# A change to a kernel

A Trainium2 kernel in raw Bass. Each change is traced through the code before it is run; then its result is given, and at the end why.

## The inputs

From the reference program:

~~~python
D_MODEL = 1024
BATCH = 1
SEQ = 512
DEPTH = 1
D_RNN = 1024
N_RNN_BLOCKS = 8
RNN_BLOCK = D_RNN // N_RNN_BLOCKS
CONV_WIDTH = 4
LRU_C = 8.0
HEAD_DIM = 64
N_Q_HEADS = 16
N_KV_HEADS = 4
Q_PER_KV = N_Q_HEADS // N_KV_HEADS
D_ATTN = N_Q_HEADS * HEAD_DIM
D_KV = N_KV_HEADS * HEAD_DIM
WINDOW = 128
BLOCK = 128
ROPE_DIM = HEAD_DIM // 4
ROPE_THETA = 500000.0
NORM_EPS = 1e-6
OFF_RNN_X = 0
OFF_RNN_G = OFF_RNN_X + D_RNN
OFF_Q = OFF_RNN_G + D_RNN
OFF_K = OFF_Q + D_ATTN
OFF_V = OFF_K + D_KV
OFF_ATTN_G = OFF_V + D_KV
OFF_MERGE_R = OFF_ATTN_G + D_ATTN
OFF_MERGE_A = OFF_MERGE_R + D_MODEL
D_IN = OFF_MERGE_A + D_MODEL
DEPTH_2 = 2
N_MIXERS = 2
N_HEADS = 16
GROUP = N_HEADS // N_KV_HEADS
IDX_HEADS = 8
IDX_DIM = 64
TOPK_MAX = 256
Q_BLOCK = 128
ROPE_THETA_2 = 10000.0
CONV_WIDTH_2 = 3
FFN_HIDDEN = int(math.ceil(8 * D_MODEL / 3 / 256) * 256)
N_A = (DEPTH_2 + 1) // 2
N_B = DEPTH_2 // 2
Q_COLS = N_HEADS * HEAD_DIM
K_COLS = N_KV_HEADS * HEAD_DIM
KI_COLS = IDX_DIM
def setup_inputs(seed=0):
    out = dict(first_inputs(seed))
    for name, value in second_inputs(seed + 1).items():
        if name != "x":
            out[name + "_2"] = value
    return out
def setup_inputs(seed=0):
    import zlib
    import numpy as np
    out = dict(_drawn_inputs(seed))
    spreads = {}
    factors = {'norm_g': 7.012,
     'conv_b': 3.225,
     'lru_b_a': 8.0,
     'lru_b_x': 8.0,
     'attn_sinks': 8.0,
     'norm1_g_2': 4.044,
     'norm2_g_2': 6.439,
     'attn_q_norm_g_2': 8.0,
     'attn_k_norm_g_2': 8.0,
     'idx_k_ln_g_2': 8.0,
     'idx_k_ln_b_2': 8.0}
    for name, (base, spread) in spreads.items():
        noise = np.random.default_rng([zlib.crc32(name.encode()), seed]).standard_normal(out[name].shape)
        drawn = base * np.exp(spread * noise) if base else spread * noise
        out[name] = __import__('jax').numpy.asarray(drawn.astype(out[name].dtype))
    for name, factor in factors.items():
        out[name] = (out[name] * factor).astype(out[name].dtype)
    return out
~~~

## The kernel

This version passes the check below. Parts that the changes do not touch are left out, as marked.

~~~python
from contextlib import ExitStack, contextmanager
import math
import numpy as np
import concourse.bass as bass
from concourse import mybir
F32 = mybir.dt.float32
F32R = mybir.dt.float32r
I32 = mybir.dt.int32
ACT = mybir.ActivationFunctionType
ALU = mybir.AluOpType
AXX = mybir.AxisListType.X
P = 128
S = 512
KC = 8
NB = S // P
BIG = KC * S
HD = 64
NKV = 4
TILE = KC * P
HALF = TILE // 2
# ... lines 21 to 46 left out
        at, n = CST[name]
# ... lines 48 to 64 left out
def first_rope_tables():
    half = 8
# ... lines 67 to 73 left out
def stream_plan():
# ... lines 75 to 77 left out
    ga, gr, mr = 28, 8, 36
    plan += [("w_in", ga), ("w_in", ga + 1)]
    for pair in FILL:
# ... lines 81 to 105 left out
FILL = [[("gr", 0), ("gr", 1)], [("gr", 2), ("gr", 3)], [("ga", 2), ("ga", 3)], [("gr", 4), ("gr", 5)],
# ... lines 107 to 112 left out
T_AO2 = T_QKV2 + 17
T_FFN0 = T_AO2 + 8
T_CONV = T_FFN0 + 2 * FFN_CHUNKS + 24
T_CONVB = T_CONV + 16
T_CO = T_CONVB + 8
T_FFN1 = T_CO + 8
# ... lines 119 to 124 left out
class Tile:
    def __init__(self, t0, i=0):
        self.t0, self.i = t0, i
        self.n = i * 4 + t0
        self.slot = t0 % 4
        self.turn = i + t0 // 4
        self.bank = t0 % 2
        self.uses = i * 2 + t0 // 2
    def next(self):
        return Tile(self.t0 + 1, self.i)
class Tally:
    def __init__(self, sem):
        self.sem, self.n = sem, 0
    def up(self, instruction, by=1):
# ... lines 139 to 156 left out
def build(nc, x, stream, ada, crow, lru_w, prm, cst, rope1, pos, out):
    with ExitStack() as ctx:
        base = (nc.sbuf_base + 31) // 32 * 32
        cursor = [base]
        def at(name, cols, where=None, dt=F32):
            if where is None:
                where = cursor[0]
                cursor[0] += (cols * 4 + 31) // 32 * 32
            return nc.alloc_sbuf_tensor_at(name, [P, cols], dt, offset=where)
        unit = [base + k * BIG * 4 for k in range(8)]
        cursor[0] = base + 8 * BIG * 4
        X = at("X", BIG, unit[0])
        H_hi = at("H_hi", BIG, unit[1], F32R)
        H_lo = at("H_lo", BIG, unit[2], F32R)
        U = at("U", BIG, unit[3])
        MG = at("MG", BIG, unit[3])
        MG_hi = at("MG_hi", BIG, unit[3], F32R)
        R = at("R", BIG, unit[4])
        YR_hi = at("YR_hi", BIG, unit[4], F32R)
        MG_lo = at("MG_lo", BIG, unit[4], F32R)
        Q = at("Q", BIG, unit[5])
        YA_hi = at("YA_hi", BIG, unit[5], F32R)
        I = at("I", BIG, unit[6])
# ... lines 180 to 192 left out
        A_hi = [at("A0_hi", BIG, unit[3], F32R), at("A1_hi", BIG, unit[5], F32R)]
# ... lines 194 to 198 left out
        W_hi = at("W_hi", 4 * HALF, dt=F32R)
        W_lo = at("W_lo", 4 * HALF, dt=F32R)
        KD = at("KD", NKV * S)
        V = at("V", NB * 2 * P)
        AW = at("AW", 4 * ADA_W)
        CROW = at("CROW", ADA_W)
        CS = at("CS", CST_COLS)
        PR = at("PR", PRM_COLS)
        MOD = at("MOD", 2 * 48)
# ... lines 208 to 213 stand in the diff
        PT1 = at("PT1", 2 * S, roped)
        sb1 = cursor[0]
        SB1 = at("SB1", 2 * 4 * 2 * P)
        KI = at("KI", S, sb1)
        WIS = at("WIS", S, sb1 + S * 4)
        WI = at("WI", NB * 8, sb1 + S * 8)
        XC = at("XC", S, sb1 + S * 12)
        SQ = at("SQ", 2 * S, unit[7] + S * 24)
# ... lines 222 to 224 left out
        SS = at("SS", S, unit[7] + S * 20)
# ... lines 226 to 232 left out
        G1 = at("G1", 2 * S)
        y2 = cursor[0]
        Y2 = at("Y2", 2 * S)
# ... lines 236 to 242 left out
        ps = [ctx.enter_context(nc.psum_tensor(f"bank{b}", [P, S], F32)) for b in range(8)]
        def sem(name):
            return ctx.enter_context(nc.semaphore(name))
# ... lines 246 to 251 left out
        hi_done, lo_done, used = sem("hi_done"), sem("lo_done"), sem("used")
        bank_free = [sem("bank_free0"), sem("bank_free1")]
# ... lines 254 to 256 left out
        prm_done = sem("prm_done")
        x_new, sq_done, ss_step = sem("x_new"), sem("sq_done"), sem("ss_step")
        var_done, root_done, rinv_done = sem("var_done"), sem("root_done"), sem("rinv_done")
        stat_mm, t1_done, h_hi_done, h_lo_done = sem("stat_mm"), sem("t1_done"), sem("h_hi_done"), sem("h_lo_done")
# ... lines 261 to 267 stand in the diff
        qraw, rot_mm, rope_done, v_done = sem("qraw"), sem("rot_mm"), sem("rope_done"), sem("v_done")
        x1_zero, half_in = sem("x1_zero"), [sem(f"half_in{k}") for k in range(3)]
        head_in, head_sq = sem("head_in"), sem("head_sq")
        ki_raw, ki_centred, ki_copy, ki_sq = sem("ki_raw"), sem("ki_centred"), sem("ki_copy"), sem("ki_sq")
# ... lines 272 to 280 left out
        fn_done, prod_done, a_hi_done, a_lo_done = sem("fn_done"), sem("prod_done"), sem("a_hi_done"), sem("a_lo_done")
# ... lines 282 to 294 left out
        def ch(t, j, n=S):
            return t[:, ds(j * S, n)]
        SPN = COL[:, 0:8]
        def gcol(layer, which, j):
            return COL[:, ds(j + (24 + 16 * layer + 8 * which), 1)]
        def mod(layer, m, j):
            return MOD[:, ds(j + (48 * layer + 8 * m), 1)]
# ... lines 302 to 314 left out
        def _(sp):
            def raw(tile, waits=True):
# ... lines 317 to 320 left out
            def ada_load(a_static, a, waits=True):
                if waits:
                    sp.wait_ge(ada_used, a - 3)
                slot = a_static % 4
# ... lines 325 to 382 left out
            for j in range(KC):
                sp.wait_ge(x_final, j + 1)
                sp.dma_start(out[:, j * S:(j + 1) * S], ch(X, j)).then_inc(out_done, 16)
            sp.wait_ge(out_done, 16 * KC)
        @block.tensor
        def _(pe):
            def linear(tile, hi, lo, chunks=KC, first=None, between=None, own=True):
                dst = ps[tile.bank][:]
                free = tile.uses if own else tile.uses - 1
                if not (isinstance(free, int) and free == 0):
                    pe.wait_ge(bank_free[tile.bank], free)
                for half in range(2):
                    sl = (2 * tile.slot + half) % 4
                    pe.wait_ge(lo_done, tile.n * 2 + (half + 1))
                    ks = range(4 * half, min(4 * half + 4, chunks))
                    for k in ks:
                        if first is not None:
                            pe.wait_ge(*first(k))
                        c = sl * HALF + (k % 4) * P
                        wh, wl = W_hi[:, c:c + P], W_lo[:, c:c + P]
                        pe.matmul(dst, wh, ch(hi, k), start=(k == 0), stop=False)
                        pe.matmul(dst, wh, ch(lo, k), start=False, stop=False)
                        mm = pe.matmul(dst, wl, ch(hi, k), start=False, stop=(k == chunks - 1))
                        if k == ks[-1]:
                            mm.then_inc(used, 1)
                        if between is not None:
                            between(k)
            def values(tile, between=None):
                nxt = tile.next()
                pe.wait_ge(bank_free[tile.bank], tile.uses)
                pe.wait_ge(bank_free[nxt.bank], nxt.uses)
                hi2, lo2 = (t[:, :].rearrange("p (t c) -> p t c", t=2) for t in (W_hi, W_lo))
                for k in range(KC):
                    if k % 4 == 0:
                        pe.wait_ge(lo_done, nxt.n * 2 + (k // 4 + 1))
                    c = (k // 4) * HALF + (k % 4) * P
                    wh, wl = hi2[:, :, c:c + P], lo2[:, :, c:c + P]
                    for n in range(NB):
                        dst = ps[n // 2][:, (n % 2) * 256:(n % 2 + 1) * 256].rearrange("p (t c) -> p t c", t=2)
                        hh, hl = (t[:, k * S + n * P:k * S + (n + 1) * P] for t in (H_hi, H_lo))
                        pe.matmul(dst, hh, wh, start=(k == 0 and n % 2 == 0), stop=False, skip_group_check=True)
                        pe.matmul(dst, hh, wl, start=False, stop=False, skip_group_check=True)
                        mm = pe.matmul(dst, hl, wh, start=False, stop=(k == KC - 1), skip_group_check=True)
                    if k % 4 == 3:
# ... lines 427 to 436 stand in the diff
                    pe.wait_ge(h_hi_done, 8 * idx + k + 1)
                    at = [((2 * tile.slot + k // 4) % 4) * HALF + (k % 4) * P for tile in (a, b)]
                    for dst, c in zip((ps[bank], ps[b.bank]), at):
                        pe.matmul(dst[:], W_hi[:, c:c + P], ch(H_hi, k), start=(k == 0), stop=False)
                        pe.matmul(dst[:], W_lo[:, c:c + P], ch(H_hi, k), start=False, stop=False)
                    pe.wait_ge(h_lo_done, 8 * idx + k + 1)
                    mm = pe.matmul(ps[bank][:], W_hi[:, at[0]:at[0] + P], ch(H_lo, k), start=False, stop=(k == 7))
                    if k % 4 == 3:
                        mm.then_inc(used, 1)
                    mm = pe.matmul(ps[b.bank][:], W_hi[:, at[1]:at[1] + P], ch(H_lo, k), start=False, stop=(k == 7))
                mm.then_inc(used, 2)
            def square_sums(z, parts, last, need=None):
                pe.wait_ge(*(need or ((sq_done, 8 * z + 8) if last else (ss_step, 8 * z + 8 - len(parts)))))
                for i, squares in enumerate(parts):
                    for n in range(NB):
                        c = 4 * i + n
                        mm = pe.matmul(ps[4][:, c:c + 1], squares[:, n * P:(n + 1) * P], cs("sel_all"),
                                       start=(c == 0 and not last), stop=(last and n == NB - 1), skip_group_check=True)
                if last:
                    mm.then_inc(stat_mm, 1)
            def stat_rows(at_col, bank):
                for n in range(NB):
                    mm = pe.transpose(ps[bank][:, n * P:(n + 1) * P],
                                      VC[:, at_col + n:at_col + n + 1].to_broadcast([P, P]), cs("ident"))
                return mm
            def busy(n, tile):
                if tile is None:
                    pe.wait_ge(ones_done, 1)
                    w, moving = MG_hi[:, 0:P], MG_hi[:, 0:S]
                else:
                    pe.wait_ge(lo_done, tile.n * 2 + 1)
                    at = 2 * tile.slot % 4 * HALF
                    w, moving = W_hi[:, at:at + P], W_hi[:, at:at + S]
                for _ in range(n):
                    pe.matmul(ps[7][:], w, moving, start=True, stop=True)
            def busy_heads(n):
                pe.wait_ge(lo_done, T_AO2 * 2 + 1)
                at = 2 * (T_AO2 % 4) % 4 * HALF
                for _ in range(n):
# ... lines 476 to 481 stand in the diff
                square_sums(z, (ch(SQ, 1),), True, need)
                busy(4, tile)
                pe.wait_ge(rinv_done, z + 1)
                stat_rows((z % 2) * 24 + 16, 2).then_inc(stat_mm, 1)
                busy(5, tile)
            def gates(i):
# ... lines 488 to 491 left out
                else:
                    pe.wait_ge(lru_in, 16)
                    pe.wait_ge(u_raw, 2)
                pe.matmul(ps[3][:], LW[:, j * P:(j + 1) * P], ch(U, j), start=True, stop=True)
                pe.matmul(ps[4][:], LW[:, (KC + j) * P:(KC + j + 1) * P], ch(U, j),
                          start=True, stop=True).then_inc(gate_mm, 1)
            def qk(s, heads=range(4)):
                g, n, keys = STEPS[s]
                w = len(keys) * P
                for h in heads:
                    m = 4 * (s - 16) + h
                    half, chunk = h % 2, 2 * g + h // 2
# ... lines 504 to 513 left out
                    mm = pe.matmul(dst, Q[rows, chunk * S + n * P:chunk * S + (n + 1) * P],
                                   KD[rows, k0:k0 + w],
                                   start=True, stop=True)
                    mm.then_inc(qk_mm, 1)
            def spread(s):
# ... lines 519 to 521 left out
                for h in range(4):
                    odd, c = h % 2, (s % 2) * 24 + 16 + h
                    mm = pe.matmul(ps[6][odd * HD:(odd + 1) * HD, (2 + h // 2) * P:(3 + h // 2) * P],
                                   SM[:, c:c + 1].to_broadcast([P, HD]), cs("ident"), start=True, stop=True)
                mm.then_inc(spread_mm, 1)
            def turn_probs(s):
# ... lines 528 to 539 left out
                for c in range(len(keys)):
# ... lines 541 to 544 left out
                    for h in range(4):
                        src = (s % 2) * 4 * width + h * w + c * P
                        to = (h % 2 * 2 + h // 2) * P
                        mm = pe.transpose(ps[banks[c]][:, to:to + P], SB[:, src:src + P], cs("ident"))
                    mm.then_inc(pt_mm, 1)
            def pv(s):
# ... lines 551 to 558 left out
                for c, kb in enumerate(keys):
# ... lines 560 to 564 left out
                    for odd in range(2):
                        mm = pe.matmul(ps[6][odd * HD:(odd + 1) * HD, 0:2 * P], V[:, at_col:at_col + HD],
# ... lines 567 to 569 left out
            def first_sums():
                pe.wait_ge(consts_in, 16)
                pe.wait_ge(ss_step, 7)
                for n in range(NB):
                    mm = pe.matmul(ps[4][:, n:n + 1], SS[:, n * P:(n + 1) * P], cs("sel_all"), start=True, stop=True)
                mm.then_inc(stat_mm, 1)
            def raw_chunk(tile, dst, k):
# ... lines 577 to 579 left out
                wh, wl = W_hi[:, c:c + P], W_lo[:, c:c + P]
# ... lines 581 to 584 left out
                mm = pe.matmul(dst[:], wh, ch(YR_lo, k), start=False, stop=(k == KC - 1))
# ... lines 586 to 665 left out
            def head_columns(squares, at_col, bank):
                for n in range(NB):
                    mm = pe.matmul(ps[bank][:, at_col + 2 * n:at_col + 2 * n + 2], squares[:, n * P:(n + 1) * P],
                                   cs("sel_head"), start=True, stop=True)
                return mm
            def head_rows(i):
                pe.wait_ge(krinv, i + 1)
                pe.wait_ge(krow_used, i)
                for n in range(NB):
                    for k in range(2):
                        c = 24 * i + 8 + 2 * n + k
                        mm = pe.matmul(ps[2][k * 64:(k + 1) * 64, n * P:(n + 1) * P],
# ... lines 678 to 683 left out
            def index(n, k):
# ... lines 685 to 692 left out
                for h in (2 * chunk, 2 * chunk + 1):
# ... lines 694 to 698 left out
                    mm = pe.matmul(ps[(5, 7)[h % 2]][:, at_col:at_col + w],
# ... lines 700 to 703 left out
            def in_qi1(k):
                if k == 3:
# ... lines 706 to 708 left out
                    for n in range(NB):
                        mm = pe.transpose(ps[5][:, n * 8:(n + 1) * 8], WIS[64:72, n * P:(n + 1) * P],
# ... lines 711 to 785 left out
            pe.wait_ge(bank_free[0], Tile(T_AO2 + T_AO2 % 2).uses)
            pe.wait_ge(bank_free[1], Tile(T_AO2 + 1 - T_AO2 % 2).uses)
# ... lines 788 to 805 left out
                    qk(s + 2)
            pv(31)
            pe.wait_ge(pt_out, PT_OUT(32))
            pe.wait_ge(pt_dve, 8)
# ... lines 810 to 822 stand in the diff
                else:
                    body(0, first)
                if sums is not None:
                    body(1, None, sums)
# ... lines 827 to 830 left out
            def ffn(t_first, layer, idx, pairs0):
                for kind, t0, bodies, _ in ffn_parts(t_first, layer):
                    if kind[0] == "gu":
                        segment(t0, bodies, H_hi, H_lo, pair=idx if kind[1] == 0 else None)
                    else:
                        g = kind[1]
                        need = pairs0 + sum(FFN_GROUPS[:g])
                        segment(t0, bodies, A_hi[g % 2], A_lo[g % 2], FFN_GROUPS[g],
                                first=lambda k, need=need: (a_lo_done, need + k + 1),
                                sums=4 if layer == 0 and g == 2 else None)
            ffn(T_FFN0, 0, 2, 16)
            norm_stat(4, Tile(T_CONV))
# ... lines 843 to 849 stand in the diff
            def split_hi(tile, halves=range(2), fn=ACT.Copy):
                act.wait_ge(raw_in[tile.slot], tile.turn * 16 + 16)
                for half in halves:
                    sl = (2 * tile.slot + half) % 4
                    if not (isinstance(tile.n, int) and 2 * tile.n + half < 4):
                        act.wait_ge(used, tile.n * 2 + (half - 3))
                    c = tile.slot * TILE + half * HALF
                    act.activation(W_hi[:, sl * HALF:(sl + 1) * HALF], RAW[:, c:c + HALF], fn).then_inc(hi_done, 1)
            def ready(tile):
                act.wait_ge(used, tile.n * 2 + 2)
            def square(k, c, source=X):
                if not (isinstance(c, int) and c < 2):
                    act.wait_ge(ss_step, c - 1)
                act.activation(ch(SQ, k % 2 if isinstance(k, int) else 0), ch(source, k), ACT.Square).then_inc(sq_done, 1)
            def root(z, w):
# ... lines 865 to 872 stand in the diff
                    if shift is None:
                        ins = act.copy(ch(H_hi, k), ch(G1, k % 2))
                    else:
                        ins = act.activation(ch(H_hi, k), ch(G1, k % 2), ACT.Identity, bias=shift(k))
                    ins.then_inc(h_hi_done, 1)
            def gate_fn(tile, fn, p, dst=None):
                ready(tile)
                if not (isinstance(p, int) and p < 2):
                    act.wait_ge(prod_done, p - 1)
                par = p % 2 if isinstance(p, int) else dst
                act.activation(ch(G1, par), ps[tile.bank][:], fn).then_inc(fn_done, 1)
            def product_hi(dst, p, par):
                act.wait_ge(prod_done, p + 1)
                act.copy(dst, ch(Y2, par)).then_inc(a_hi_done, 1)
# ... lines 887 to 889 left out
            act.activation(VK[:, 0:1], MG_hi[:, 0:1].bitcast(F32), ACT.Sqrt)
            split_hi(Tile(0))
            for k in range(KC):
                if k % 2 == 0:
                    act.wait_ge(x_in[k // 2], 16)
                act.activation(ch(YA_hi, k), ch(X, k), ACT.Copy, scale=pr("norm_g", k)).then_inc(raw_hi_done, 1)
                act.activation(ch(R, k), ch(X, k), ACT.Square).then_inc(sq_done, 1)
# ... lines 897 to 901 left out
            for k in range(KC):
# ... lines 903 to 907 left out
                act.copy(ch(H_hi, k), ch(G1, k % 2)).then_inc(h_hi_done, 1)
            act.copy(SS[:, :], ps[2][:]).then_inc(rows_out, 1)
            def gates_out(i):
                j = U_ORDER[i]
                act.wait_ge(gate_mm, i + 1)
                act.activation(ch(R, j), ps[3][:], ACT.Sigmoid, bias=pr("b_a", j)).then_inc(gate_out, 1)
                act.activation(ch(I, j), ps[4][:], ACT.Sigmoid, bias=pr("b_x", j)).then_inc(gate_out, 1)
            def u_out(t):
# ... lines 916 to 919 left out
                act.activation(ch(U, t), bank[:], ACT.Identity, scale=pr("conv_w", 24 + t),
                               bias=pr("conv_b", t)).then_inc(u_raw, 1)
# ... lines 922 to 981 left out
            def exps(s):
# ... lines 983 to 987 left out
                for h in range(4):
# ... lines 989 to 992 left out
                    else:
                        act.activation(SB[:, a:a + w], SB[:, a:a + w], ACT.Exp, bias=SM[:, m + 4 + h:m + 5 + h],
                                       scale=q_scale(n, 4 * g + h),
# ... lines 996 to 1024 left out
            def ga_out(t, j):
# ... lines 1026 to 1030 left out
                act.sem_inc(bank_free[t % 2], 1)
            ga_n = [0]
            act.wait_ge(crow_in, 16)
            act.activation(CROW[:], CROW[:], ACT.Silu).then_inc(crow_done, 1)
# ... lines 1035 to 1039 left out
            def fn_free(t):
                fn_count[0] += 1
                act.wait_ge(fn_done, fn_count[0])
                act.sem_inc(bank_free[t % 2], 1)
# ... lines 1044 to 1061 left out
            for s in range(16):
# ... lines 1063 to 1071 left out
                if s:
                    heads_hi(s - 1)
                    fill_hi(s - 1, 1)
                if s < 15:
# ... lines 1076 to 1097 stand in the diff
            with act.Fori(0, 4) as i:
                pair_body(T_MA, i, ACT.Sigmoid, 16, MG_hi, 16)
            for k in range(KC):
                split_hi(Tile(T_WO + k + 1))
# ... lines 1102 to 1105 left out
                act.activation(ch(SQ, 0), ch(X, k), ACT.Square).then_inc(sq_done, 1)
                act.wait_ge(ss_step, 8 + 2 * k)
                act.activation(ch(SQ, 1), ch(X, k), ACT.Square, scale=pr("final_g", k)).then_inc(sq_done, 1)
# ... lines 1109 to 1117 left out
            def index_keys_out():
                tile = Tile(T_QKV2)
                ready(tile)
                act.copy(ch(QR, 0), ps[PAIR_BANK][:]).then_inc(ki_raw, 1)
                act.mul(WIS[64:72, :], ps[PAIR_BANK][64:72, :], 8 ** -0.5 * HD ** -0.5).then_inc(wi_done, 1)
                act.wait_ge(ki_raw, 1)
                act.wait_ge(wi_done, 1)
                act.sem_inc(bank_free[tile.bank], 1)
            def index_keys_centred():
                act.wait_ge(ki_centred, 1)
                act.copy(XC[:, :], ps[2][:]).then_inc(ki_copy, 1)
                act.activation(ch(SQ, 0), ps[2][:], ACT.Square).then_inc(ki_sq, 1)
                act.wait_ge(wi_mm, 1)
                act.copy(WI[:, :], ps[5][:, 0:32]).then_inc(wi_done, 1)
# ... lines 1132 to 1198 left out
            for s in range(16, 32):
# ... lines 1200 to 1204 left out
                probs_out(s, (2,) if s == 27 else None)
                if s > 17:
                    heads_hi(s - 2)
                if s == 27:
# ... lines 1209 to 1230 stand in the diff
                    elif kind[1] < 2:
                        with act.Fori(0, bodies) as i:
                            for q in range(4):
                                split_hi(Tile(t0 + q + 1, i))
                    elif layer == 0:
                        residual_squares(t0, c0)
# ... lines 1237 to 1239 left out
            ffn(T_FFN0, 0, 24, 32)
            root(4, 1)
            norm_hi(3, lambda k: mod(1, 0, k), Tile(T_CONV + 2))
            pair_body(T_CONV, 0, ACT.Copy, 24 + 22, None, 24 + 22, True)
            with act.Fori(1, 4) as i:
                pair_body(T_CONV, i, ACT.Copy, 24 + 22, None, 24 + 22)
            with act.Fori(0, 2) as i:
# ... lines 1247 to 1262 stand in the diff
                    fnn += 2 * bodies
                elif kind[1] < 2:
                    with act.Fori(0, bodies) as i:
                        for q in range(4):
# ... lines 1267 to 1271 left out
        def _(pool):
            pool.memset(MG_hi[:, 0:S].bitcast(F32), 1.0).then_inc(ones_done, 1)
# ... lines 1274 to 1278 left out
            def low_half(tile, half):
                sl = (2 * tile.slot + half) % 4
                pool.wait_ge(hi_done, tile.n * 2 + (half + 1))
                c = tile.slot * TILE + half * HALF
                w = slice(sl * HALF, (sl + 1) * HALF)
                pool.tensor_tensor(W_lo[:, w], RAW[:, c:c + HALF], W_hi[:, w], ALU.subtract).then_inc(lo_done, 1)
            pool.wait_ge(lo_done, 6)
# ... lines 1286 to 1288 left out
            for j in range(KC):
                pool.wait_ge(gate_out, 2 * KC)
# ... lines 1291 to 1333 left out
            def y_region(t, s):
                g, n, _ = STEPS[s]
                return t[:, :].rearrange("p (k t) -> p k t", t=S)[:, 2 * g:2 * g + 2, n * P:(n + 1) * P]
            for s in range(16, 31):
# ... lines 1338 to 1343 stand in the diff
            def link(ins):
                chain.up(ins)
                dve.wait_ge(dve_chain, chain.n)
            def split_lo(tile, halves=range(2)):
                for half in halves:
                    sl = (2 * tile.slot + half) % 4
                    dve.wait_ge(hi_done, tile.n * 2 + (half + 1))
                    c = tile.slot * TILE + half * HALF
                    w = slice(sl * HALF, (sl + 1) * HALF)
                    dve.tensor_tensor(W_lo[:, w], RAW[:, c:c + HALF], W_hi[:, w], ALU.subtract).then_inc(lo_done, 1)
            def ready(tile):
                dve.wait_ge(used, tile.n * 2 + 2)
# ... lines 1356 to 1379 left out
            def variance(z, w):
                dve.wait_ge(stat_mm, STAT_COLS(z))
                dve.sem_inc(ss_step, 1)
                a = (z % 2) * 24
                dve.tensor_scalar(VC[:, a:a + 4 * w], ps[4][:, 0:4 * w], EPS, None, ALU.add).then_inc(var_done, 1)
            def inverse(z, w):
                dve.wait_ge(root_done, z + 1)
                a = (z % 2) * 24
                v, r, t = VC[:, a:a + 4 * w], VC[:, a + 16:a + 16 + 4 * w], VC[:, a + 8:a + 8 + 4 * w]
                link(dve.reciprocal(r, t))
                link(dve.tensor_tensor(t, v, r, ALU.mult))
                link(dve.scalar_tensor_tensor(out=t, in0=t, scalar=-0.5, in1=r, op0=ALU.mult, op1=ALU.mult))
                dve.scalar_tensor_tensor(out=r, in0=t, scalar=1.5, in1=r, op0=ALU.add, op1=ALU.mult).then_inc(rinv_done, 1)
            def inv_rms(z):
                variance(z, 1)
                inverse(z, 1)
                dve.wait_ge(stat_mm, STAT_ROWS(z))
            def norm_lo(idx, gain, shift=None, third=None):
                def lo(k):
                    dve.wait_ge(h_hi_done, 8 * idx + k + 1)
                    if shift is None:
                        ins = dve.tensor_tensor(ch(H_lo, k), ch(G1, k % 2), ch(H_hi, k), ALU.subtract)
                    else:
                        ins = dve.scalar_tensor_tensor(out=ch(H_lo, k), in0=ch(G1, k % 2), scalar=shift(k),
                                                       in1=ch(H_hi, k), op0=ALU.add, op1=ALU.subtract)
                    ins.then_inc(h_lo_done, 1)
                for k in range(KC):
                    if k >= 2:
                        dve.wait_ge(h_lo_done, 8 * idx + k - 1)
                    dve.scalar_tensor_tensor(out=ch(G1, k % 2), in0=ch(X, k), scalar=gain(k), in1=ps[2][:],
                                             op0=ALU.mult, op1=ALU.mult).then_inc(t1_done, 1)
                    if k:
                        lo(k - 1)
                lo(KC - 1)
                if third is not None:
                    split_lo(third, (0,))
# ... lines 1416 to 1901 left out
            def score(s, h):
# ... lines 1903 to 1909 left out
                dve.tensor_tensor_reduce(out=SB2[:, a:a + w], in0=ps[QK_BANK(s, h)][:, 0:w], in1=BIAS[:, n * S:n * S + w],
                                         scale=1.0, scalar=-3e38, op0=ALU.add, op1=ALU.max,
# ... lines 1912 to 1951 left out
                        query_roots(2)
                    minus_max(s + 2)
            y_scaled(31)
# ... lines 1955 to 1966 stand in the diff
                    dve.wait_ge(x_new, c0 - 8 + k + 1)
# ... lines 1968 to 1985 stand in the diff
                        jj = i * 2 + h
# ... lines 1987 to 1995 stand in the diff
                                          ALU.subtract).then_inc(a_lo_done, 1)
                    if with_ada:
                        ada_step(q, i + r)
            def ffn(t_first, layer, p0, f0, y0, c0):
                r = ADA_COLS // 4
                for kind, t0, bodies, with_ada in ffn_parts(t_first, layer):
                    if kind[0] == "gu":
                        if kind[1] == 0:
                            swiglu_body(t0, 0, p0, f0, y0, 0, with_ada, r, True)
                        with dve.Fori(1 if kind[1] == 0 else 0, bodies) as i:
                            swiglu_body(t0, i, p0, f0, y0, kind[1], with_ada, r)
                        p0 += 2 * bodies
                        f0 += 2 * bodies
                        y0 += 2 * bodies
                    elif kind[1] < 2:
                        with looped(dve, bodies, chain, 4) as i:
                            for q in range(4):
# ... lines 2013 to 2019 left out
                                dve.sem_inc(bank_free[tile.bank], 1)
# ... lines 2021 to 2024 left out
                    else:
                        for k in range(KC):
# ... lines 2027 to 2030 left out
                            dve.scalar_tensor_tensor(out=ch(X, k), in0=ps[tile.bank][:], scalar=mod(layer, 5, k),
                                                     in1=ch(X, k), op0=ALU.mult, op1=ALU.add).then_inc(x_final, 1)
                            if k < 6:
                                dve.wait_ge(x_final, k + 1)
                                dve.sem_inc(bank_free[tile.bank], 1)
# ... lines 2036 to 2041 left out
            def conv_body(i, behind_norm=False):
                for q in range(4):
# ... lines 2044 to 2048 left out
                    if q % 2:
                        h = q // 2
                        par = h % 2
                        ready(tile)
                        dve.wait_ge(fn_done, i * 2 + (46 + h + 1))
                        z = ch(Y2, par)
                        link(dve.tensor_tensor(z, ps[tile.bank][:], ch(G1, par), ALU.mult))
                        dve.sem_inc(bank_free[tile.bank], 1)
# ... lines 2057 to 2067 left out
                        ins.then_inc(prod_done, 1)
                        dve.wait_ge(prod_done, i * 2 + (46 + h + 1))
# ... lines 2070 to 2072 left out
            with dve.Fori(0, 2) as i:
                for q in range(4):
                    tile = Tile(T_CONVB + q, i)
                    split_lo(tile.next())
                    ready(tile)
                    par = q % 2
                    j = i * 4 + q
                    dve.wait_ge(a_lo_done, i * 4 + (16 + 22 + q))
                    dve.tensor_tensor(ch(Y2, par), ps[tile.bank][:], ch(ZC, j), ALU.mult).then_inc(prod_done, 1)
# ... lines 2082 to 2090 stand in the diff
for _bits in (6, 12):
    _unit = 2.0 ** -_bits if not TWO_PI_PARTS else 2.0 ** -17
    _part = math.floor(_rest / _unit) * _unit
    TWO_PI_PARTS.append(_part)
# ... lines 2095 to 2098 left out
PAIR_BANK = 3
# ... lines 2100 to 2106 left out
def KD_AT(head, half):
    return (head // 2 + (0 if head % 2 == half else 2)) * S
# ... lines 2109 to 2114 left out
def STAT_ROWS(z):
    return 2 * z + 2
# ... lines 2117 to 2123 left out
def column_tiles(w):
    rows, cols = w.shape
# ... lines 2126 to 2140 left out
    for layer in range(2):
# ... lines 2142 to 2154 left out
        at, n = PRM[name]
# ... lines 2156 to 2188 left out
~~~

## The check

Each version is built for the chip and then run in the instruction-level simulator with its race detector on. The run must end, and the outputs must be finite and agree with the reference within bounds. A version can fail by a data race, a semaphore race, a deadlock, NaN or inf, wrong values, a read of memory that it has not written, or a refusal by the build. The simulator fills memory that was never written with NaN and refuses most reads of bytes that still belong to an earlier tile.

## Change 1, to the kernel above

~~~diff
--- before.py
+++ after.py
@@ -208,6 +208,9 @@
         MODR = at("MODR", 2 * 48)
         MODQ = at("MODQ", 4)
         COL = at("COL", 96)
+        put_hi, put_lo = (None, MG_hi, H_hi), (None, MG_lo, H_lo)
+        SH = at("SH", 16, None, F32R)
+        RB = at("RB", 4)
         SM = at("SM", 64)
         roped = cursor[0]
         ROPE = at("ROPE", 2 * S)
@@ -261,7 +264,8 @@
         x_final = sem("x_final")
         ones_done = sem("ones_done")
         raw_hi_done, raw_lo_done = sem("raw_hi_done"), sem("raw_lo_done")
-        rows_out, u_raw = sem("rows_out"), sem("u_raw")
+        rows_out, u_raw, raw_out = sem("rows_out"), sem("u_raw"), sem("raw_out")
+        shift_cols, shift_mm = sem("shift_cols"), sem("shift_mm")
         u_done, gate_mm, gate_out = sem("u_done"), sem("gate_mm"), sem("gate_out")
         b2_done, root_b = sem("b2_done"), sem("root_b")
         ta_done, iu_done, states_done = sem("ta_done"), sem("iu_done"), sem("states_done")
@@ -427,10 +431,10 @@
                         mm.then_inc(used, 1 if k == 3 else 3)
                     if between is not None:
                         between(k)
-            def linear_pair(t0, idx, bank=PAIR_BANK):
+            def linear_pair(t0, idx, bank=PAIR_BANK, own=True):
                 a, b = Tile(t0), Tile(t0 + 1)
                 if b.uses:
-                    pe.wait_ge(bank_free[b.bank], b.uses)
+                    pe.wait_ge(bank_free[b.bank], b.uses if own else b.uses - 1)
                 for k in range(KC):
                     if k % 4 == 0:
                         pe.wait_ge(lo_done, b.n * 2 + k // 4 + 1)
@@ -476,6 +480,33 @@
                     pe.matmul(ps[4][:, 2 * P:4 * P], W_hi[:, at:at + P], W_hi[:, at:at + 2 * P], start=True, stop=True)
             def early_sums(z):
                 return lambda k: square_sums(z, (SS,), False) if k == 5 else None
+            def put_off_chunk(tile, r, k):
+                if k % 4 == 0:
+                    pe.wait_ge(lo_done, tile.n * 2 + k // 4 + 1)
+                c = ((2 * tile.slot + k // 4) % 4) * HALF + (k % 4) * P
+                wh, wl = W_hi[:, c:c + P], W_lo[:, c:c + P]
+                pe.wait_ge(raw_hi_done, 8 * r + k + 1)
+                pe.matmul(ps[5][:], wh, ch(put_hi[r], k), start=(k == 0), stop=False)
+                pe.matmul(ps[5][:], wl, ch(put_hi[r], k), start=False, stop=False)
+                pe.matmul(ps[6][:, 0:2], wh, SH[:, 2 * k:2 * k + 2], start=(k == 0), stop=False)
+                mm = pe.matmul(ps[6][:, 0:2], wl, SH[:, 2 * k:2 * k + 2], start=False, stop=(k == KC - 1))
+                if k == KC - 1:
+                    mm.then_inc(shift_mm, 1)
+                pe.wait_ge(raw_lo_done, 8 * r + k + 1)
+                mm = pe.matmul(ps[5][:], wh, ch(put_lo[r], k), start=False, stop=(k == KC - 1))
+                if k % 4 == 3:
+                    mm.then_inc(used, 1)
+            def put_off(z, tile, r):
+                pe.wait_ge(shift_cols, r)
+                for k in range(3):
+                    put_off_chunk(tile, r, k)
+                square_sums(z, (ch(SQ, 1),), True)
+                for k in range(3, 6):
+                    put_off_chunk(tile, r, k)
+                pe.wait_ge(rinv_done, z + 1)
+                stat_rows((z % 2) * 24 + 16, 2).then_inc(stat_mm, 1)
+                for k in range(6, KC):
+                    put_off_chunk(tile, r, k)
             def norm_stat(z, tile, need=None):
                 if tile is not None:
                     busy(5, tile)
@@ -810,13 +841,16 @@
             for q in range(8):
                 linear(Tile(T_AO2 + q), YA_hi, YA2_lo, first=(lambda k: (y_lo_done, 29 + k // 2 if k < 4 else 32)) if q == 0 else None,
                        between=early_sums(3) if q == 7 else None)
-            norm_stat(3, Tile(T_FFN0))
+            put_off(3, Tile(T_FFN0), 1)
             def segment(t0, bodies, hi, lo, chunks=KC, first=None, pair=None, sums=None):
                 def body(i, f, s=None):
                     for q in range(4):
                         linear(Tile(t0 + q, i), hi, lo, chunks, first=f if q == 0 else None,
                                between=early_sums(s) if q == 3 and s is not None else None)
-                if pair is not None:
+                if pair in (2, 4):
+                    linear_pair(t0 + 1, pair, own=False)
+                    linear(Tile(t0 + 3), hi, lo, own=False)
+                elif pair is not None:
                     linear_pair(t0, pair)
                     linear(Tile(t0 + 2), hi, lo, own=False)
                     linear(Tile(t0 + 3), hi, lo)
@@ -843,7 +877,7 @@
             segment(T_CONV, 4, H_hi, H_lo, pair=3)
             segment(T_CONVB, 2, H_hi, H_lo)
             segment(T_CO, 2, B_hi, B_lo, first=lambda k: (a_lo_done, 16 + 22 + k + 1), sums=5)
-            norm_stat(5, Tile(T_FFN1))
+            put_off(5, Tile(T_FFN1), 2)
             ffn(T_FFN1, 1, 4, 16 + 22 + 8)
         @block.scalar
         def _(act):
@@ -865,8 +899,15 @@
                 act.wait_ge(var_done, z + 1)
                 a = (z % 2) * 24
                 act.activation(VC[:, a + 8:a + 8 + 4 * w], VC[:, a:a + 4 * w], ACT.Sqrt).then_inc(root_done, 1)
-            def norm_hi(idx, shift=None, third=None):
+            def norm_hi(idx, shift=None, third=None, raw=None):
                 for k in range(KC):
+                    if raw is not None and k == 0:
+                        split_hi(Tile(raw + 2), (0,), ACT.Identity)
+                        ready(Tile(raw))
+                    if raw is not None and k == 1:
+                        split_hi(Tile(raw + 2), (1,), ACT.Identity)
+                    if raw is not None and k == 6:
+                        split_hi(Tile(raw + 3), (0,), ACT.Identity)
                     if k == 7 and third is not None:
                         split_hi(third, (0,), ACT.Identity)
                     act.wait_ge(t1_done, 8 * idx + k + 1)
@@ -1076,22 +1117,29 @@
                     fill_gate(s, 0)
                     fill_hi(s, 0)
             heads_hi(15)
-            def pair_body(t0, i, fn, p0, dst_hi, b0, behind_norm=False):
+            def pair_body(t0, i, fn, p0, dst_hi, b0, behind_norm=False, raw=0):
                 for q in range(2):
                     ga, gb = Tile(t0 + 2 * q, i), Tile(t0 + 2 * q + 1, i)
                     pn = i * 2 + (p0 + q)
                     par = (p0 + q) % 2
                     first = behind_norm and q == 0
-                    if first:
+                    if first and raw:
+                        split_hi(Tile(t0 + 3), (1,))
+                    elif first:
                         split_hi(gb.next(), (1,))
                     elif not behind_norm:
                         split_hi(ga.next())
                     ready(ga)
                     act.wait_ge(prod_done, pn - 1)
-                    act.activation(ch(G1, par), ps[PAIR_BANK if first else ga.bank][:], fn).then_inc(fn_done, 1)
+                    if first and raw:
+                        act.wait_ge(raw_out, raw)
+                        act.activation(ch(G1, par), ch(Y2, 1 - par), fn, bias=RB[:, 2:3]).then_inc(fn_done, 1)
+                    else:
+                        act.activation(ch(G1, par), ps[PAIR_BANK if first else ga.bank][:], fn).then_inc(fn_done, 1)
                     act.wait_ge(fn_done, i * 2 + (b0 + q + 1))
                     act.sem_inc(bank_free[ga.bank], 1)
-                    split_hi(gb.next().next() if first else gb.next())
+                    if not (first and raw):
+                        split_hi(gb.next().next() if first else gb.next())
                     if dst_hi is not None:
                         product_hi(ch(dst_hi, i * 2 + q), pn, par)
             assert p[0] == 16 and fn_count[0] == 16
@@ -1209,22 +1257,25 @@
                     exps(s + 1)
             heads_hi(30)
             heads_hi(31)
-            def residual_squares(t0, c0):
+            def residual_squares(t0, c0, gain=None, r=0):
                 for k in range(KC):
                     split_hi(Tile(t0 + k + 1))
                     if k == 7:
                         split_hi(Tile(t0 + 9))
                     act.wait_ge(x_new, c0 - 8 + k + 1)
                     square(k, c0 + k)
-            residual_squares(T_AO2, 24)
+                    if gain is not None:
+                        act.activation(ch(put_hi[r], k), ch(X, k), ACT.Copy, scale=gain(k)).then_inc(raw_hi_done, 1)
+            residual_squares(T_AO2, 24, lambda k: gcol(0, 1, k), 1)
             root(3, 1)
-            norm_hi(2, lambda k: mod(0, 3, k), Tile(T_FFN0 + 2))
+            norm_hi(2, lambda k: mod(0, 3, k), None, T_FFN0)
+            act.copy(SS[:, :], ps[2][:]).then_inc(rows_out, 1)
             def ffn(t_first, layer, pairs0, c0):
                 pn = pairs0
                 for kind, t0, bodies, _ in ffn_parts(t_first, layer):
                     if kind[0] == "gu":
                         if kind[1] == 0:
-                            pair_body(t0, 0, ACT.Silu, pn, A_hi[0], pn, True)
+                            pair_body(t0, 0, ACT.Silu, pn, A_hi[0], pn, True, 1)
                         with act.Fori(1 if kind[1] == 0 else 0, bodies) as i:
                             pair_body(t0, i, ACT.Silu, pn, A_hi[kind[1] % 2], pn)
                         pn += 2 * bodies
@@ -1247,16 +1298,17 @@
                 for q in range(4):
                     split_hi(Tile(T_CONVB + q + 1, i))
                     product_hi(ch(B_hi, i * 4 + q), i * 4 + (24 + 22 + 8 + q), q % 2)
-            residual_squares(T_CO, 40)
+            residual_squares(T_CO, 40, lambda k: gcol(1, 1, k), 2)
             root(5, 1)
-            norm_hi(4, lambda k: mod(1, 3, k), Tile(T_FFN1 + 2))
+            norm_hi(4, lambda k: mod(1, 3, k), None, T_FFN1)
+            act.copy(SS[:, :], ps[2][:]).then_inc(rows_out, 1)
             ffn2_p = 24 + 22 + 8 + 8
             pn = ffn2_p
             fnn = 24 + 22 + 8
             for kind, t0, bodies, _ in ffn_parts(T_FFN1, 1):
                 if kind[0] == "gu":
                     if kind[1] == 0:
-                        pair_body(t0, 0, ACT.Silu, pn, A_hi[0], fnn, True)
+                        pair_body(t0, 0, ACT.Silu, pn, A_hi[0], fnn, True, 2)
                     with act.Fori(1 if kind[1] == 0 else 0, bodies) as i:
                         pair_body(t0, i, ACT.Silu, pn, A_hi[kind[1] % 2], fnn)
                     pn += 2 * bodies
@@ -1338,6 +1390,11 @@
                 pool.wait_ge(y_hi_done, s + 1)
                 heads = YT2[:, (s % 2) * 2 * P:(s % 2 + 1) * 2 * P].rearrange("p (k t) -> p k t", k=2)
                 pool.tensor_tensor(y_region(YA2_lo, s), heads, y_region(YA_hi, s), ALU.subtract).then_inc(y_lo_done, 1)
+            for t0 in (T_FFN0, T_FFN1):
+                pool.wait_ge(lo_done, 2 * (t0 + 2))
+                for t in (t0 + 2, t0 + 3):
+                    for half in range(2):
+                        low_half(Tile(t), half)
         @block.vector
         def _(dve):
             chain = Tally(dve_chain)
@@ -1955,12 +2012,35 @@
             dve.wait_ge(y_hi_done, 32)
             dve.tensor_tensor(y_region(YA2_lo, 31), YT2[:, 2 * P:4 * P].rearrange("p (k t) -> p k t", k=2),
                               y_region(YA_hi, 31), ALU.subtract).then_inc(y_lo_done, 1)
-            def residual(t0, c0, layer, m, x0):
+            def put_off_shift(layer, m):
+                cols = MOD[:, 48 * layer + 8 * m:48 * layer + 8 * m + 8]
+                sh = SH[:, :].rearrange("p (k two) -> p two k", two=2)
+                link(dve.tensor_copy(sh[:, 0], cols))
+                dve.tensor_tensor(sh[:, 1], cols, sh[:, 0], ALU.subtract).then_inc(shift_cols, 1)
+            def put_off_rms(z, t0):
+                variance(z, 1)
+                inverse(z, 1)
+                split_lo(Tile(t0 + 1), (1,))
+                dve.wait_ge(stat_mm, STAT_ROWS(z))
+            def put_off_out(t0, r):
+                dve.wait_ge(shift_mm, r)
+                link(dve.tensor_copy(RB[:, 0:2], ps[6][:, 0:2]))
+                link(dve.tensor_tensor(RB[:, 2:3], RB[:, 0:1], RB[:, 1:2], ALU.add))
+                dve.wait_ge(rows_out, r + 1)
+                ready(Tile(t0))
+                dve.tensor_tensor(ch(Y2, 1), ps[5][:], SS[:, :], ALU.mult).then_inc(raw_out, 1)
+            def residual(t0, c0, layer, m, x0, r=0, gain=None):
+                def low(k):
+                    dve.wait_ge(raw_hi_done, 8 * r + k + 1)
+                    dve.scalar_tensor_tensor(out=ch(put_lo[r], k), in0=ch(X, k), scalar=gain(k), in1=ch(put_hi[r], k),
+                                             op0=ALU.mult, op1=ALU.subtract).then_inc(raw_lo_done, 1)
                 for k in range(KC):
                     tile = Tile(t0 + k)
                     split_lo(tile.next())
                     if k == 7:
                         split_lo(Tile(t0 + 9), (0,))
+                    if gain is not None and k:
+                        low(k - 1)
                     ready(tile)
                     dve.scalar_tensor_tensor(out=ch(X, k), in0=ps[tile.bank][:], scalar=mod(layer, m, k),
                                              in1=ch(X, k), op0=ALU.mult, op1=ALU.add).then_inc(x_new, 1)
@@ -1968,18 +2048,20 @@
                     dve.sem_inc(bank_free[tile.bank], 1)
                     if k < 7:
                         sum_square(c0 + k, k == 0)
+                    elif gain is not None:
+                        low(7)
                     else:
                         split_lo(Tile(t0 + 9), (1,))
-            residual(T_AO2, 24, 0, 2, 0)
-            inv_rms(3)
-            norm_lo(2, lambda k: gcol(0, 1, k), lambda k: mod(0, 3, k), Tile(T_FFN0 + 2))
+            put_off_shift(0, 3)
+            residual(T_AO2, 24, 0, 2, 0, 1, lambda k: gcol(0, 1, k))
+            put_off_rms(3, T_FFN0)
+            norm_lo(2, lambda k: gcol(0, 1, k), lambda k: mod(0, 3, k))
+            put_off_out(T_FFN0, 1)
             def swiglu_body(t0, i, p0, f0, y0, g, with_ada, r, behind_norm=False):
                 for q in range(4):
                     tile = Tile(t0 + q, i)
                     if not behind_norm or q == 3:
                         split_lo(tile.next())
-                    elif q == 0:
-                        split_lo(Tile(t0 + 2), (1,))
                     if q % 2:
                         h = q // 2
                         par = (p0 + h) % 2
@@ -1987,9 +2069,8 @@
                         ready(tile)
                         dve.wait_ge(fn_done, i * 2 + (f0 + h + 1))
                         dve.wait_ge(a_lo_done, i * 2 + (y0 + h))
-                        dve.tensor_tensor(ch(Y2, par), ps[tile.bank][:], ch(G1, par), ALU.mult).then_inc(prod_done, 1)
-                        if behind_norm and q == 1:
-                            split_lo(Tile(t0 + 3))
+                        gated = ps[PAIR_BANK if behind_norm and q == 1 else tile.bank]
+                        dve.tensor_tensor(ch(Y2, par), gated[:], ch(G1, par), ALU.mult).then_inc(prod_done, 1)
                         dve.wait_ge(a_hi_done, i * 2 + (y0 + h + 1))
                         dve.sem_inc(bank_free[tile.bank], 1)
                         dve.tensor_tensor(ch(A_lo[g % 2], jj), ch(Y2, par), ch(A_hi[g % 2], jj),
@@ -2082,9 +2163,12 @@
                     dve.wait_ge(a_hi_done, i * 4 + (16 + 22 + q + 1))
                     dve.sem_inc(bank_free[tile.bank], 1)
                     dve.tensor_tensor(ch(B_lo, j), ch(Y2, par), ch(B_hi, j), ALU.subtract).then_inc(a_lo_done, 1)
-            residual(T_CO, 40, 1, 2, 0)
-            inv_rms(5)
-            norm_lo(4, lambda k: gcol(1, 1, k), lambda k: mod(1, 3, k), Tile(T_FFN1 + 2))
+            dve.wait_ge(shift_mm, 1)
+            put_off_shift(1, 3)
+            residual(T_CO, 40, 1, 2, 0, 2, lambda k: gcol(1, 1, k))
+            put_off_rms(5, T_FFN1)
+            norm_lo(4, lambda k: gcol(1, 1, k), lambda k: mod(1, 3, k))
+            put_off_out(T_FFN1, 2)
             ffn(T_FFN1, 1, 62, 54, 46, 0)
 TWO_PI_PARTS = []
 _rest = 2 * math.pi
~~~

### Trace

1. Hunks in order.
- Allocation: SH (16 columns, F32R), RB (4 columns), aliases `put_hi`, `put_lo` over MG_hi/H_hi and MG_lo/H_lo.
- Semaphores raw_out, shift_cols, shift_mm.
- PE: `linear_pair` gains `own`; `put_off_chunk`/`put_off` use banks 5 and 6; `norm_stat(3)` and `norm_stat(5)` are replaced; `segment` for pair 2 and 4 runs tiles t0+1 and t0+2 as the pair, then t0+3.
- ACT: `norm_hi` takes `raw`, `pair_body` takes `raw`, `residual_squares` writes put_hi, `SS` is copied from ps[2].
- Pool: low halves of tiles t0+2 and t0+3.
- DVE: `put_off_shift`, `put_off_rms`, `put_off_out`, `low`, and a changed `swiglu_body`.

2. Algebra. Tile t0 computes W·(gain·x) in ps[5] and W·shift in ps[6]. RB[:,2:3] is the sum of W·sh_hi and W·sh_lo, using wh and wl. Y2 = ps[5]*rms row, and ACT applies fn(Y2 + RB). That equals W(gain·x·rms + shift). `norm_lo` uses the same `gcol(0,1,k)` as gain, so gains agree. The wl·lo product is dropped, as in `linear`.

3. Space. SH adds 64 bytes; RB takes 16 rounded to 32. Growth is 96 bytes per partition, and `unit` addresses precede it. It closes.

4. Region r=2: put_hi is H_hi, put_lo is H_lo. `norm_hi(4)` then writes H_hi chunk k while `put_off_chunk` may still read it. The norm needs t1_done, which follows `dve.wait_ge(stat_mm, STAT_ROWS(z))`. The stat rows mm is issued after chunks 0..5, before chunks 6 and 7. What orders the ACT write of H_hi chunks 6 and 7 after PE reads them? In `norm_hi` at k == 0, `ready(Tile(raw))` waits used >= 2n+2. The `used` increment for k=7 is on the last matmul of chunk 7, reading put_lo. Matmuls complete in program order, so all reads are over. DVE writes H_lo only after h_hi_done of this norm. Closed.

5. Do `residual` chunks overwrite H while the T_CO segment still reads something there? Segment T_CO reads B_hi, B_lo. H_hi/H_lo were read by T_CONV and T_CONVB, complete before T_CO. raw_hi write k waits x_new, which follows ready(T_CO tile), hence PE is past. For r=1, MG_hi occupies unit[3] and MG_lo unit[4]; T_AO2 reads YA_hi (unit[5]) and YA2_lo, whose address is left out. `busy` with tile None reads MG_hi only at the start. A_hi[0] also lies in unit[3]; its first write, `product_hi(A_hi[0])`, follows prod_done and all of the put-off chunks. Closed.

6. Increment values. raw_hi_done: first kernel norm gives 8, then r=1 reaches 16, r=2 reaches 24; waits are 8r+k+1. raw_lo_done is assumed to have 8 from the first layer. rows_out was 1, then 2 and 3; `put_off_out` waits r+1. shift_cols 1, 2; shift_mm 1, 2; raw_out 1, 2. All are consistent.

7. `used` arithmetic. Tile n gives two increments. put_off gives k=3 and k=7 one each: the total is 2(T_FFN0)+2. `linear_pair(t0+1)` gives one at k=3, one at k%4==3 for k=7, then 2 on the final: total 4 for two tiles. Then `linear(t0+3)` gives 2. Closed.

8. Slots for halves: weight half-slot sl = (2*slot+half)%4, so two tiles are resident. Tile t0+2 half 0 overwrites tile t0 half 0 and needs used >= 2n-3 with n=t0+2, i.e. 2t0+1, given at k=3. Half 1 needs 2t0+2, given at k=7. Tile t0+3 half 0 needs used >= 2(t0+3)-3 = 2t0+3, which is the pair's k=3 increment. In `norm_hi`, that split stands at k == 6, before h_hi_done of chunks 6 and 7. The pair's k=3 step needs h_hi and h_lo of chunks 0..3, lo of chunks 3 produced by DVE after t1 of chunk 4. These need ACT chunk 4, done. The pair at k=0 needs lo_done for b = t0+2, half 0: 2(t0+2)+1. Pool supplies it after hi_done. At k=4 it needs 2(t0+2)+2: half 1, split at k=1. So no cycle there.

9. Who writes hi_done and lo_done before? `residual_squares` splits up to t0+8 and t0+9 of T_AO2, i.e. T_FFN0 and T_FFN0+1. DVE `residual`: split_lo up to tile t0+8; k=7 splits t0+9 half 0; half 1 was in the else branch, now in `put_off_rms`. Total lo_done becomes 2(T_FFN0+2), which Pool waits for. T_FFN0+1 half 1 requires hi_done, from ACT before norm; closed. RAW slot for tile t0+3 depends on the sp loads, gated by lines left out, unchanged by tile counts.

10. Pool then does t0+2 and t0+3, four increments. DVE's next split_lo is `swiglu_body` at q==3: tile t0+4, waiting hi_done >= 2(t0+4)+1. Could DVE's increment of lo_done precede Pool's? ACT splits in order: t0+3 half 1 in `pair_body` q=0, t0+4 at q=1 `split_hi(gb.next())`. ACT's t0+4 half 0 waits used >= 2(t0+4)-3 = 2t0+5. That is the pair's final increment (2t0+6 total). DVE's t0+4 half 0 write is after hi_done, while Pool may still be working on t0+3 half 1.

11. Is that a semaphore race? The PE wait for t0+3 half 1 is lo_done >= 2(t0+3)+2 = 2t0+8. Available increments: Pool t0+3 half 1, or DVE t0+4 half 0. Before DVE gets there, at q==3 it has passed q=1's work: ready(t0+1), fn_done, prod, then q==3 `split_lo(tile.next())` stands before ready(t0+3). What orders DVE's t0+4 half 0 after Pool's t0+3 half 1? hi_done for t0+4 half 0 requires ACT `used` >= 2t0+5, then for half 0 only the pair. The pair does not need t0+3's low half. ACT t0+4 half 0 follows ACT t0+3 half 1 directly on its queue, and Pool's low_half of 1024/2 columns takes longer than ACT's. The intervening waits are q=1 of `pair_body`: `ready(ga)` with ga = t0+2, i.e. used >= 2t0+6, `prod_done` and fn_done. No wait on lo_done there.

12. ACT order re-read: q=0: split t0+3 half 1 (used >= 2t0+4, the pair's k=7 increment), ready(ga = t0), raw_out wait, activation, bank release, product_hi, which waits prod_done of the first product. q=1: `behind_norm` is True, so `elif not behind_norm` skips; ready(t0+2), activation, release, `split_hi(gb.next())` = t0+4. Its half 1 waits used >= 2t0+6. So nothing on ACT requires PE's linear(t0+3) to finish. Pool's work on t0+3 half 1 is ordered to the t0+4 split only by time.

13. Half locations: t0+4 half 0 goes to half-slot of t0+2 half 0, distinct from t0+3 half 1, so there is no data conflict. PE's wait 2t0+8 could be met by Pool's 7th plus DVE's increment while Pool's last is missing. DVE and Pool increment lo_done with no order between. Does the earlier code have Pool and DVE share lo_done with a guard? `pool.wait_ge(lo_done, 6)` and the new `pool.wait_ge(lo_done, 2 * (t0 + 2))` guard DVE-to-Pool; Pool-to-DVE needs the converse. At t0+3 `linear` also needs bank_free, `uses-1`, with t0+3's bank equal to t0+1's.

14. Any implicit path: does DVE wait for something that PE's linear(t0+3) gives, before its q==3 split? At q=2 DVE has no wait except possibly `ada_step(q, i + r)` after q steps, left out in part. At q=1 DVE waits ready(t0+1), fn_done, a_lo_done, a_hi_done. None includes t0+3's low half. So the path is missing in the printed lines.

15. Remaining places. Bank counts with own=False: the pair's b=t0+2 has bank parity of t0; put_off wrote ps[5], so the bank of tile t0 is unused and `b.uses - 1` suffices; t0+1 goes to PAIR_BANK 3 and t0+3 needs only uses-1. `Y2` chunk 1 is written by put_off_out and read as `ch(Y2, 1 - par)`, par = (16)%2 = 0, and 62%2 = 0; the product writes par 0. Operand ps[6][:,0:2] with fp32r is legal by shape. `dve.wait_ge(shift_mm, 1)` guards SH reuse.

16. The fault ranked first is the lo_done pair of unordered increments (steps 10 to 14): wait 2t0+8 can be met by DVE's or Pool's increment. The detector checks order and not timing, so a semaphore race is the forecast.

Verdict before the run: it fails with a semaphore race (chance of passing: 22 in 100).

### Result

The version failed with a semaphore race.

~~~text
SemaphoreRace: DVE (I-14665) increments semaphore 119:lo_done from 210 to 211 and is not ordered after PE (I-5209)'s wait for it >= 209, which can be met by Pool (I-12165) (incremented it to 209) and also by this update: on hardware the wait may pass after either.
~~~

## Trying a fix

Steps 10 to 14 found it. With T_FFN0 likely 101, 209 is 2t0+7: PE's wait in `linear(Tile(t0 + 3))` for half 0, met by Pool's third increment. DVE's 210 to 211 is `split_lo` of t0+4 at q == 3. The repair must order it after Pool's four increments.

~~~diff
--- before.py
+++ after.py
@@ -2061,4 +2061,6 @@
                 for q in range(4):
                     tile = Tile(t0 + q, i)
+                    if behind_norm and q == 3:
+                        dve.wait_ge(lo_done, 2 * (t0 + 4))
                     if not behind_norm or q == 3:
                         split_lo(tile.next())
~~~

DVE now starts tile t0+4 only once `lo_done` is 2(t0+4), so its increments follow those that PE's waits count, for T_FFN0 and T_FFN1 alike. No cycle is seen: Pool needs only `hi_done` of t0+3, whose second half ACT splits after `used` reaches 2t0+4, before DVE's q == 3. No count or space changes. The remaining risk is a second fault in the put-off path, such as an overlay in left-out lines or a rounding bound. Chance of passing: 77 in 100.

The patched version passed the check.

The run confirms that holding DVE's split of t0+4 removes the reported race; the patched version was not run on a chip. The patch cures the fault and gives up the overlap of that split with Pool's work. "must order it after Pool's four increments" is too strong: order after PE's waits would also do. "Pool needs only `hi_done` of t0+3" is false: it also needs `lo_done` at 2(t0+2) and `hi_done` of t0+2. The value 101 is a marked guess resting on left-out lines.

## Why change 1 failed

An increment that a wait did not count, but by which the wait could also be met, must come after that wait, or after the increments that it counted. Before the change DVE split the low halves of t0+2, t0+3 and t0+4 itself, so its own queue kept `lo_done` in order.

A chip could be harmed: a wait counts increments whoever made them, and the Trainium skill's overview says engines synchronize only through semaphores. PE could then multiply with stale `W_lo`. For half 0 of tile t0+3 ACT makes its split back in `norm_hi` at `k == 6`, and for half 1 at the start of `pair_body`; nothing shown measures how likely a chip is to meet the fault on either.

The trace in hindsight. The forecast was right, by the real cause. Steps 10 to 14 decided it. The trace tied the fault to the wait for 2t0+8, half 1 of tile t0+3; the message names the wait for half 0 of the same tile, one lower.

Step 11 is false in "follows ACT t0+3 half 1 directly on its queue": the waits, the activation, the bank release and `product_hi` stand between, as step 12 lists. Its "takes longer than ACT's" is a guess. Step 13 is inexact in "Pool's 7th": Pool makes four increments here, and the one meant is its third, to 2t0+7.

Step 15 is false in "par = (16)%2 = 0": `ffn(T_FFN0, 0, 24, 32)` gives 24, also even. Step 8 is inexact in "These need ACT chunk 4": `lo(3)` waits for `h_hi_done` of chunk 3, and the `t1` of chunk 4 waits only for `h_lo_done` of chunk 2, so ACT chunk 3 is enough; its conclusion stands.

Steps 5, 6, 9 and 14 lean partly on left-out lines. The patched version's pass leaves no other fault for this check.

To carry over. When part of a run of counted increments moves to another engine, check the handover both ways. At each handover the increments of the engine that takes over, where a wait does not count them but could be met by them, must be ordered after the other engine's increments that the wait counts, or after that wait itself. A wait for the other engine's last increment is one way to get that order.
